# A change to a kernel

A Trainium2 kernel in raw Bass. Each change is traced through the code before it is run; then its result is given, and at the end why.

## The inputs

From the reference program:

~~~python
D_MODEL = 1024
BATCH = 1
SEQ = 512
DEPTH = 2
DEC_BATCH = 8
DEC_SEQ = 1
PAST_LEN = 4096
PAGE_SIZE = 128
N_EVEN = (DEPTH + 1) // 2
N_ODD = DEPTH // 2
POOL_WINDOWS = (2, 4, 8, 16)
POOL_GROUPS = len(POOL_WINDOWS)
POOL_WIDTH = D_MODEL // 2
POOL_GW = POOL_WIDTH // POOL_GROUPS
POOL_BUF = max(POOL_WINDOWS) - 1
MLSTM_HEADS = 4
MLSTM_WIDTH = D_MODEL // 2
MLSTM_HEAD_DIM = MLSTM_WIDTH // MLSTM_HEADS
MLSTM_CHUNK = 128
MIX_WIDTH = POOL_WIDTH + MLSTM_WIDTH
IN_AB = POOL_WIDTH + 4 * MLSTM_WIDTH + 2 * MLSTM_HEADS
S5_GROUP_WIDTH = 16
S5_GROUPS = D_MODEL // S5_GROUP_WIDTH
S5_STATE = 64
S5_CHUNK = 128
S5_DT_MIN = 1e-3
S5_DT_MAX = 1e-1
MOE_GROUPS = 4
MOE_EXPERTS_PER_GROUP = 8
MOE_EXPERTS = MOE_GROUPS * MOE_EXPERTS_PER_GROUP
MOE_TOP_K = 2
MOE_HIDDEN = 256
RMS_EPS = 1e-6
kernel_name = 'hybrid_pool_mlstm_s5_hmoe_step'
~~~

The reference program's inputs, by name, type and shape:

~~~text
x_prompt: float32 [1, 512, 1024]
x_sample: float32 [8, 1, 1024]
state_pool: float32 [1, 8, 15, 512]
state_mlstm_c: float32 [1, 8, 4, 128, 128]
state_mlstm_n: float32 [1, 8, 4, 128]
state_mlstm_m: float32 [1, 8, 4]
state_s5_re: float32 [1, 8, 64, 64]
state_s5_im: float32 [1, 8, 64, 64]
norm_mix: float32 [2, 1024]
norm_ffn: float32 [2, 1024]
norm_final: float32 [1024]
w_in_ab: float32 [1, 1024, 2568]
b_gates: float32 [1, 8]
pool_w: float32 [1, 4, 128, 128]
pool_scale: float32 [1, 512]
w_out_ab: float32 [1, 1024, 1024]
s5_lam_re: float32 [1, 64, 64]
s5_lam_im: float32 [1, 64, 64]
s5_log_step: float32 [1, 64]
s5_b_re: float32 [1, 64, 64, 16]
s5_b_im: float32 [1, 64, 64, 16]
s5_c_re: float32 [1, 64, 16, 64]
s5_c_im: float32 [1, 64, 16, 64]
s5_d: float32 [1, 1024]
w_glu: float32 [1, 1024, 2048]
moe_w_group: float32 [2, 1024, 4]
moe_b_group: float32 [2, 4]
moe_w_expert: float32 [2, 1024, 32]
moe_b_expert: float32 [2, 32]
moe_w_gate: float32 [2, 32, 1024, 256]
moe_w_up: float32 [2, 32, 1024, 256]
moe_w_down: float32 [2, 32, 256, 1024]
~~~

## The kernel

This version passes the check below. Parts that the changes do not touch are left out, as marked.

~~~python
from contextlib import ExitStack
from math import pi
import numpy as np
import concourse.bass as bass
from concourse import mybir
F32 = mybir.dt.float32
I32 = mybir.dt.int32
ALU = mybir.AluOpType
ACT = mybir.ActivationFunctionType
AX = mybir.AxisListType.X
P = 128
D = 1024
KC = D // P
SEQ = 512
NS = 8
NT = SEQ + NS
TILES = SEQ // P
ROWS = [P] * TILES + [NS]
# ... lines 19 to 28 left out
E = 32
CAP = 64
ROUNDS = -(-NT // CAP)
EP = E // 2
# ... lines 33 to 40 left out
for _name, _n in [("ident", P), ("before", P), ("ones", P), ("causal", P), ("window", 4 * NS),
# ... lines 42 to 46 left out
def constants():
# ... lines 48 to 54 left out
    put("ones", np.ones((P, P), np.float32))
# ... lines 56 to 104 left out
ORDER = (0, 1, 2, TILES, TILES - 1)
# ... lines 106 to 109 left out
ROUTED += [("tr", 4), ("pos", 3), ("lg", 4), ("pos", 4), ("total", 0)]
def routed(l, *job):
    return len(ROUTED) * l + ROUTED.index(job) + 1
# ... lines 113 to 141 left out
def bass_hybrid_step(nc, T):
    ctx = ExitStack()
    with ctx:
        sems = {}
        def sem(name):
            if name not in sems:
                sems[name] = ctx.enter_context(nc.semaphore(name))
            return sems[name]
        arena = ctx.enter_context(nc.sbuf_tensor("arena", [P, ARENA], F32))
        idx_list = ctx.enter_context(nc.sbuf_tensor("idx_list", [P, EP], I32))
        idx_dest = ctx.enter_context(nc.sbuf_tensor("idx_dest", [P, EP], I32))
        idx_now = ctx.enter_context(nc.sbuf_tensor("idx_now", [P, 4], I32))
        idx_back = ctx.enter_context(nc.sbuf_tensor("idx_back", [P, 10], I32))
        most = ctx.enter_context(nc.sbuf_tensor("most", [P, 2], I32))
# ... lines 156 to 176 left out
        ident, before, ones, causal = const("ident"), const("before"), const("ones"), const("causal")
        X = place(X_AT, 5, D)
# ... lines 179 to 193 left out
        ohw, ids, ohp = small(5, 2, E), small(5, 2, E), small(5, 2, E)
        first, me, hit = small(E), small(E), small(2, E)
        OH, PRE, both = small(5, E), small(5, E), small(E)
# ... lines 197 to 200 left out
        cntmax = small(1)
# ... lines 202 to 212 left out
        WL = small(EP)
        empty = small(EP)
# ... lines 215 to 265 left out
        OHR = [[place(A + 17536 + P * q, P) for q in range(10)],
# ... lines 267 to 335 left out
        def tile_rows(a, i):
            return a[0:ROWS[i], i, :]
# ... lines 338 to 344 left out
        def first_slots(step, g, l, k):
            t = ORDER[k]
            n = ROWS[t]
# ... lines 348 to 350 left out
            for j in range(2):
                hot = OHR[l][5 * j + t][0:n].rearrange("p (e s) -> p e s", e=2)
# ... lines 353 to 363 left out
        def combined_order(l):
            return range(5) if l else ORDER
# ... lines 366 to 382 left out
        def list_slot(l, b):
            return role(l, ROWS_ROLE)[:, b, 0:E]
        def total_slot(l):
            return role(l, SMALL_ROLE)[:, 0, P:P + E]
# ... lines 387 to 390 left out
        def _(sp):
# ... lines 392 to 479 left out
            def experts(l):
                def turns(r):
                    def pair(p, i):
                        n = 2 * p + E * r
                        for s in range(2):
                            sp.wait_ge(sem(f"gu_done_{l}"), n + s + 1)
                            load_gate_up(l, 2 * (p + SLOTS[l]) + s, i, s)
                        for b in range(2):
                            sp.wait_ge(sem(f"down_done_{l}"), n + b + 1)
                            load_down(l, p + SLOTS[l], i, b)
                    if not isinstance(r, int):
# ... lines 491 to 494 left out
                    if l == 0 or not isinstance(r, int):
# ... lines 496 to 500 left out
                    if l == 0:
                        with sp.Fori(0, EP - 1) as p:
                            pair(p, 0)
                    else:
                        with sp.Fori(0, 4) as k:
                            for i in range(3):
                                pair(3 * k + i, i)
                        pair(12, 0)
# ... lines 509 to 514 left out
                for k, t in enumerate(combined_order(l)):
                    for j in range(2):
                        at = NT * j + P * t
                        load(YG[l][t][j][0:ROWS[t]], yd[l][at:at + ROWS[t]], f"yg_in_{t}")
                    if l and k == 0:
                        load(GB, T["norms"][4], "norm_in")
                sp.wait_ge(sem("most_ready"), l + 1)
                n = sp.value_load(most[0:1, l:l + 1], min_val=0, max_val=NT)
                with sp.If(n > CAP):
                    with sp.Fori(1, ROUNDS) as r:
# ... lines 525 to 542 left out
            sp.wait_ge(sem("v_ready"), EP)
# ... lines 544 to 571 left out
            sp.wait_ge(sem("routed"), routed(1, "main", 4))
            for s in range(2):
                load_gate_up(1, 4 + s, 2, s)
            sp.wait_ge(sem("routed"), routed(1, "lg", 4))
# ... lines 576 to 589 left out
        def _(pe):
# ... lines 591 to 602 left out
            for i in range(5):
                n = ROWS[i]
# ... lines 605 to 686 left out
            numerator(0)
            project(19)
            numerator(1)
            numerator(2)
            for g in range(4):
                pe.wait_ge(sem("pool_mixed"), g + 1)
                ring.wait_free(pe, "pw", g)
                o = slot("pw", g)
                for b in range(2):
                    mm = pe.matmul(o[:, b, 0:HALF], PW[:, g], DT[:, g, b * HALF:(b + 1) * HALF], start=True, stop=True)
                full(mm)
            numerator(3)
            for c in range(TILES):
                ring.wait_emptied(pe, "num", c)
                ring.wait_free(pe, "hT", c)
                o = slot("hT", c)
                transposes(("hT", c), [(o[:, 0, h * P:(h + 1) * P], HM[:, c, h]) for h in range(H)])
            pe.wait_ge(sem("w_out_in"), 16)
            for g in range(4):
                ring.wait_emptied(pe, "pw", g)
            ring.wait_emptied(pe, "hT", TILES - 1)
            def sample_product(o, x, w):
                for k0 in range(0, KC, 4):
                    for b in range(2):
                        for q in range(4):
                            kc = k0 + q
# ... lines 713 to 718 stand in the diff
                    assert ROUTED[emitted[0]] == job
                    emitted[0] += 1
                    mm.then_inc(sem("routed"), 1)
                def first_use(n):
                    ring.wait_emptied(pe, *ROLES[l][n])
                def main(k, *between):
                    if k < 2:
                        first_use(k)
                    else:
                        pe.wait_ge(sem("x_tile"), 10 * l + k - 1)
                    o = main_slot(l, k)
                    i = ORDER[k]
                    if i == TILES:
                        if l == 0:
                            pe.wait_ge(sem("mlstm_parts"), 4)
                        done(sample_product(o, x, w), "main", k)
                        return
                    for q in range(4):
                        b, k0 = q // 2, 4 * (q % 2)
                        if k == 0:
                            w_ready(q)
                        for kc in range(k0, k0 + 4):
                            mm = pe.matmul(o[:, b, :], tokens_of(kc, i), w[:, kc, b * 512:(b + 1) * 512],
                                           start=kc == 0, stop=kc == KC - 1)
                        if q < len(between):
                            for what, kk in between[q]:
                                what(kk)
                    done(mm, "main", k)
                def transpose(k):
                    i = ORDER[k]
                    n = ROWS[i]
# ... lines 750 to 753 left out
                    pe.wait_ge(sem("x_tile"), 10 * l + k + 1)
                    o = role(l, ROWS_ROLE)
                    for kc in range(KC):
                        mm = pe.transpose(o[:, kc // 4, (kc % 4) * P:(kc % 4) * P + n], X[0:n, i, kc * P:(kc + 1) * P],
                                          ident[0:n, 0:n])
                    done(mm, "tr", k)
                def logits(k):
                    n = ROWS[ORDER[k]]
                    if k == 0:
                        first_use(SMALL_ROLE)
                    else:
                        pe.wait_ge(sem("lg_read"), 5 * l + k)
                    pe.wait_ge(sem("tr_copied"), 5 * l + k + 1)
                    o = role(l, SMALL_ROLE)
                    for kc in range(KC):
                        mm = pe.matmul(o[0:n, 0, 0:36], HTB[l][k % 2][:, kc, 0:n], WR[l][:, kc], start=kc == 0,
                                       stop=kc == KC - 1)
                    done(mm, "lg", k)
                def position(k):
                    t = ORDER[k]
                    n = ROWS[t]
                    pe.wait_ge(sem("chosen"), 5 * l + k + 1)
                    if k in (1, 2):
                        pe.wait_ge(sem("ranked"), 5 * l + 1)
                    o = pos_slot(l, k)[0:n]
                    mm = pe.matmul(o, before[0:n, 0:n], OH[0:n, t], start=True, stop=k == 0)
                    if k:
# ... lines 781 to 793 stand in the diff
                main(3)
                main(4, [(transpose, 2)], [(logits, 2), (transpose, 3)], [(logits, 3), (position, 1), (position, 2)])
# ... lines 796 to 827 stand in the diff
                    kc = 4 * b + q
                    mm = pe.transpose(ps[:, b, q * P:(q + 1) * P], XG[l][half][:, kc * P:(kc + 1) * P], ident)
                mm.then_inc(sem(f"xt_done_{l}"), 1)
            def experts(l):
                def turns(r):
                    if not isinstance(r, int):
                        pe.wait_ge(sem(f"lists_{l}"), 3 * r + 1)
                        for b, what in enumerate((ids, ohw)):
                            for q in range(10):
                                mm = pe.matmul(ps[:, b, 0:E], OHR_AGAIN[l][q], what[:, q % 5, q // 5], start=q == 0,
                                               stop=q == 9)
                            mm.then_inc(sem(f"list_done_{l}"), 1)
                    if isinstance(r, int):
                        pe.wait_ge(sem("most_ready"), l + 1)
                    else:
                        pe.wait_ge(sem(f"lists_{l}"), 3 * r + 3)
                    pe.sem_inc(sem("marks"), 1)
                    def tokens(p, half, b):
                        pe.wait_ge(sem(f"xg_in_{l}_{half}"), 8 * (p - half) + 128 * r + 16 * half)
                        transpose_tokens(l, half, b)
                    def hidden(p, s):
                        pe.wait_ge(sem(f"act_ready_{l}"), 2 * p + E * r + s + 3)
                        pe.transpose(ps[:, 4 + s, 0:P], ACTB[l][s], ident).then_inc(sem(f"at_done_{l}"), 1)
                    def loads(i):
                        return -(-(EP - i) // SLOTS[l])
                    def down(p, i, lap):
                        pe.wait_ge(sem(f"at_ready_{l}"), 2 * p + E * r + 2)
                        pe.wait_ge(sem(f"y_ready_{l}"), 2 * p + E * r + 2)
                        for b in range(2):
                            if l == 0:
                                pe.wait_ge(sem(f"wd_in_{l}_{b}"), 16 * lap + 256 * r + 16)
                            elif b == 0:
                                pe.wait_ge(sem(f"wd_in_{l}_{i}"), 32 * lap + 32 * loads(i) * r + 32)
                            for f in range(2):
                                for s in range(2):
                                    mm = pe.matmul(ps[CAP * s:CAP * s + CAP, 6 + b, :], AT[l][s][:, CAP * f:CAP * f + CAP],
                                                   WD[l][i][b][:, 2 * s + f], start=f == 0, stop=f == 1)
                            mm.then_inc(sem(f"down_done_{l}"), 1)
                    def pair(p, half, i, lap, follows=True):
                        for s in range(2):
                            pe.wait_ge(sem(f"wgu_in_{l}_{i}_{s}"), 16 * lap + 16 * loads(i) * r + 16)
                            pe.wait_ge(sem(f"xt_ready_{l}"), 2 * p + E * r + 2)
                            for kc in range(KC):
                                for f in range(2):
                                    mm = pe.matmul(ps[CAP * f:CAP * f + CAP, 2 + s, 0:256],
                                                   XT[l][:, kc, CAP * s:CAP * s + CAP],
# ... lines 874 to 879 stand in the diff
                                mm = pe.transpose(pick_slot(t), PICK[l][:, t], ident)
                            mm.then_inc(sem("picks_by_pe"), 1)
                        for s in range(2):
                            hidden(p, s)
                            if follows:
                                tokens(p + 1, 1 - half, s)
                        down(p, i, lap)
                        if l == 0 and isinstance(r, int):
                            pe.wait_ge(sem("v_ready"), p + 1)
                            pe.wait_ge(sem("m_copied"), p + 1)
                            for j in range(2):
                                for ri in range(2):
                                    mm = pe.transpose(ps[:, 4 + j, P * (1 + ri):P * (2 + ri)],
                                                      (VR, VI)[ri][half][:, j].rearrange("p l c -> p (l c)"),
                                                      ident)
                            mm.then_inc(sem("m_turned"), 1)
                    if not isinstance(r, int):
# ... lines 897 to 903 stand in the diff
                            pe.wait_ge(sem("most_ready"), l + 1)
                            most_rows = pe.value_load(most[0:1, l:l + 1], min_val=0, max_val=NT)
# ... lines 906 to 914 stand in the diff
                        for p in range(12, EP):
                            pair(p, p % 2, p % 3, p // 3, follows=p < EP - 1)
                    if isinstance(r, int):
                        order = combined_order(l)
                        def stored(k):
                            t = order[k]
                            pe.wait_ge(sem(f"yg_in_{t}"), 32 * l + 32)
                            m = ROWS[t]
                            for b in range(2):
                                pe.matmul(last_slot(k)[0:m, b, :], ident[0:m, 0:m],
                                          YG[l][t][1][0:m, 512 * b:512 * b + 512], start=True, stop=False)
                        def picked(k):
                            t = order[k]
                            m = ROWS[t]
                            for b in range(2):
                                mm = pe.matmul(last_slot(k)[0:m, b, :], PICK[l][:, t, 0:m], YL[l][:, b], start=False, stop=True)
                            mm.then_inc(sem("picks_by_pe"), 1)
                        pe.wait_ge(sem("picks_by_act"), 2 * l + 1)
                        stored(0)
                        pe.wait_ge(sem(f"y_ready_{l}"), E + 2)
                        pe.wait_ge(sem("picks_by_act"), 2 * l + 2)
                        picked(0)
                        for k in range(1, 5):
                            if k == 3 and l == 0:
                                pe.wait_ge(sem("m_copied"), 17)
                            if k == 4:
                                pe.wait_ge(sem(f"combined_{l}"), 1)
# ... lines 942 to 951 left out
                with pe.If(n > CAP):
                    drained()
                    with pe.Fori(1, ROUNDS) as r:
# ... lines 955 to 1037 left out
            def glu(i, kcs=range(KC)):
                o = slot("gl", 0, i)
                n = ROWS[i]
# ... lines 1041 to 1104 left out
        def _(act):
            a = nc.scalar
            chain = [0]
            def step(ins):
                chain[0] += 1
                ins.then_inc(sem("act_steps"), 1)
                act.wait_ge(sem("act_steps"), chain[0])
# ... lines 1112 to 1198 left out
            def router(l, gate):
                n = 2 * l + 1
                def squares(k):
# ... lines 1202 to 1204 left out
                    tile_squares(act, n, ORDER[k], HB[l][k % 3], k)
                def turned(k):
                    act.wait_ge(sem("routed"), routed(l, "tr", k))
                    m = ROWS[ORDER[k]]
# ... lines 1209 to 1211 left out
                def normal(k):
                    i = ORDER[k]
# ... lines 1214 to 1217 left out
                    act.dma_start(hd[i * P:i * P + ROWS[i], :], buf[0:ROWS[i]]).then_inc(sem("h_out"), 16)
# ... lines 1219 to 1227 left out
                for k in range(2):
                    gate(k)
                    look_at(k)
                    tile_root(act, n, ORDER[k], k)
# ... lines 1232 to 1234 left out
                tile_root(act, n, ORDER[2], 2)
                look_at(3)
                normal(2)
                tile_root(act, n, ORDER[3], 3)
# ... lines 1239 to 1245 left out
                tile_root(act, n, ORDER[4], 4)
                normal(4)
                act.wait_ge(sem("softmax_args"), l + 1)
# ... lines 1249 to 1253 left out
            def experts(l):
                def turns(r):
                    if isinstance(r, int):
                        step(a.activation(warm, ident[:, 0:1], ACT.Silu))
                    act.sem_inc(sem("marks"), 1)
                    def pair(p, last=False):
                        n = 2 * p + E * r
                        for s in range(2):
                            act.wait_ge(sem(f"gu_done_{l}"), n + s + 1)
                            act.wait_ge(sem(f"act_ready_{l}"), n + 2)
                            a.activation(SIL[l][s], ps[:, 2 + s, 0:P], ACT.Silu).then_inc(sem(f"silu_{l}"), 1)
                        if last:
                            act.wait_ge(sem("picks_by_pe"), 6 * l + 1)
                            step(a.copy(PICK[l][:, 0:4].rearrange("p t n -> p (t n)"), ps[:, 0, :]))
                            a.copy(PICK[l][:, 4], pick_slot(4)).then_inc(sem("picks_by_act"), 1)
                            act.wait_ge(sem(f"y_out_{l}_1"), 112)
                            act.wait_ge(sem(f"down_done_{l}"), E)
                            a.activation(YL[l][:, 1], ps[:, 7, :], ACT.Copy, scale=WL[:, EP - 1:EP]
                                         ).then_inc(sem("picks_by_act"), 1)
                    with act.Fori(0, EP - 1) as p:
                        pair(p)
                    if isinstance(r, int):
                        act.wait_ge(sem("most_ready"), l + 1)
                        most_rows = act.value_load(most[0:1, l:l + 1], min_val=0, max_val=NT)
                    pair(EP - 1, isinstance(r, int))
                    act.sem_inc(sem("marks"), 1)
                    if isinstance(r, int):
# ... lines 1281 to 1283 left out
                if l == 0:
                    act.wait_ge(sem("v_ready"), EP)
                    act.wait_ge(sem("m_turned"), EP + 2)
# ... lines 1287 to 1296 left out
                with act.If(n > CAP):
                    with act.Fori(1, ROUNDS) as r:
# ... lines 1299 to 1308 left out
                    if l == 0:
                        done = [14]
                        def again(ins):
                            done[0] += 1
                            ins.then_inc(sem(f"rounds_done_{l}"), 1)
                            act.wait_ge(sem(f"rounds_done_{l}"), done[0])
# ... lines 1315 to 1368 left out
            def gate(ch, k):
                i = ORDER[k] if ch else k
# ... lines 1371 to 1376 left out
                elif ch:
                    act.wait_ge(sem("routed"), routed(1, "main", k))
# ... lines 1379 to 1382 left out
                a.activation(SIG[q % 2][0:ROWS[i]], src, ACT.Sigmoid).then_inc(sem("sig_ready"), 1)
# ... lines 1384 to 1388 left out
        def _(dve):
            v = nc.vector
            chain = [0]
            def step(ins):
                chain[0] += 1
                ins.then_inc(sem("dve_steps"), 1)
                dve.wait_ge(sem("dve_steps"), chain[0])
# ... lines 1396 to 1406 left out
            def ht_out(i):
                take(dve, "ht", i)
                n = ROWS[i]
# ... lines 1410 to 1529 left out
            step(v.tensor_reduce(sden[:, 4:8], prod, AX, ALU.add))
# ... lines 1531 to 1568 left out
            def choose(l, k):
                t = ORDER[k]
                n = ROWS[t]
                one = slice(t, t + 1)
                dve.wait_ge(sem("routed"), routed(l, "lg", k))
                v.scalar_tensor_tensor(LG[0:n, t], role(l, SMALL_ROLE)[0:n, 0, 0:36], rstd[0:n, one], BR[l][0:n],
                                       ALU.mult, ALU.add).then_inc(sem("lg_read"), 1)
                dve.wait_ge(sem("lg_read"), 5 * l + k + 1)
                gl, el = LG[0:n, t, 0:4], LG[0:n, t, 4:36]
                step(v.tensor_reduce(gmax[0:n, one], gl, AX, ALU.max))
                stt(gfirst[0:n], gl, gmax[0:n, one], const("revg")[0:n], ALU.is_equal, ALU.mult)
                step(v.tensor_reduce(gtop[0:n], gfirst[0:n], AX, ALU.max))
# ... lines 1581 to 1583 left out
                for j, top in enumerate((m1, m2)):
                    step(v.tensor_reduce(top[0:n, one], me[0:n], AX, ALU.max))
                    stt(first[0:n], me[0:n], top[0:n, one], const("reve")[0:n], ALU.is_equal, ALU.mult)
                    step(v.tensor_reduce(ET[0:n, j, one], first[0:n], AX, ALU.max))
# ... lines 1588 to 1590 left out
                v.tensor_tensor(OH[0:n, t], ohp[0:n, t, 0], ohp[0:n, t, 1], ALU.add).then_inc(sem("chosen"), 1)
                dve.wait_ge(sem("chosen"), 5 * l + k + 1)
                if k:
                    tt(both if k == 4 else PRE[:, k + 1], PRE[:, k] if k > 1 else OH[:, ORDER[0]], OH[:, t], ALU.add)
                tokid = const("tokid")[0:n].rearrange("p (j t) -> p t j", j=2)[:, t]
                tt(ids[0:n, t], ohp[0:n, t], spread(tokid, E), ALU.mult)
            def rank(l, k):
                t = ORDER[k]
                n = ROWS[t]
                dve.wait_ge(sem("routed"), routed(l, "pos", max(k, 2) if k else 0))
                tt(hit[0:n], ohp[0:n, t], spread_mid(pos_slot(l, k)[0:n], 2), ALU.mult)
                step(v.tensor_reduce(RK[0:n, :, t], hit[0:n], AX, ALU.add))
                ts(OHR[l][t][0:n], const("iota")[0:n], RK[0:n, 0, t:t + 1], None, ALU.is_equal)
                v.tensor_scalar(OHR[l][5 + t][0:n], const("iota")[0:n], RK[0:n, 1, t:t + 1], None, ALU.is_equal
                                ).then_inc(sem("ranked"), 1)
                dve.wait_ge(sem("ranked"), 5 * l + k + 1)
            def recip(l, k):
                i = ORDER[k]
# ... lines 1609 to 1611 left out
            def variance(l, k):
                tile_variance(dve, 2 * l + 1, ORDER[k], k)
            def mixed(k):
                i = ORDER[k]
                dve.wait_ge(sem("routed"), routed(0, "main", k))
                n = ROWS[i]
# ... lines 1618 to 1632 left out
            def sample_of_mlstm():
                dve.wait_ge(sem("kb_in"), 48)
                tt(KB, KB, CS, ALU.mult)
                step(v.tensor_reduce(rs, KB, AX, ALU.add))
                tt(MIX[:, H:2 * H, SEQ:NT], rs.rearrange("p (n h) -> p h n", h=H), Zo[:, :, SEQ:NT], ALU.mult)
                dve.sem_inc(sem("mlstm_parts"), 1)
            def router(l, produce):
# ... lines 1640 to 1642 left out
                choose(l, 0)
                produce(1)
                if l == 0:
                    sample_of_mlstm()
                variance(l, 1)
                recip(l, 1)
                choose(l, 1)
                rank(l, 0)
                produce(2)
                variance(l, 2)
                produce(3)
                recip(l, 2)
                choose(l, 2)
                variance(l, 3)
                recip(l, 3)
                choose(l, 3)
                produce(4)
                dve.sem_inc(sem("x_mixed"), 1)
                rank(l, 1)
                rank(l, 2)
                variance(l, 4)
                rank(l, 3)
                recip(l, 4)
                choose(l, 4)
                tt(gexp, LG[:, :, 0:4], spread(gmax, 4), ALU.subtract)
                tt(dexp, m2, m1, ALU.subtract)
                dve.sem_inc(sem("softmax_args"), 1)
# ... lines 1670 to 1675 stand in the diff
                ts(dsum, dexp, 1.0, None, ALU.add)
                step(v.reciprocal(dsum, dsum))
                tt(pw_[:, 0], dsum, gw, ALU.mult)
                tt(pw_[:, 1], pw_[:, 0], dexp, ALU.mult)
                for j in range(2):
                    tt(ohw[:, :, j], ohp[:, :, j], spread(pw_[:, j], E), ALU.mult)
                dve.sem_inc(sem("weighted"), 1)
# ... lines 1683 to 1692 stand in the diff
                ts(EID, ET, -float(CAP), float(E * CAP), ALU.mult, ALU.add)
                dve.wait_ge(sem(f"list_done_{l}"), 2)
                of_pairs(WL, list_slot(l, 1), step)
                dve.sem_inc(sem(f"lists_{l}"), 1)
            def tokens_out(l, n, b):
                dve.wait_ge(sem(f"xt_done_{l}"), n + b + 5)
                v.tensor_tensor(XT[l][:, 4 * b:4 * b + 4], ps[:, b, :].rearrange("p (k t) -> p k t", k=4),
                                spread(GK[:, l, 4 * b:4 * b + 4], P), ALU.mult).then_inc(sem(f"xt_ready_{l}"), 1)
            def of_pairs(out, src, step):
                step(v.tensor_copy(out[0:CAP], src[0:CAP, 0:E:2]))
                step(v.tensor_copy(out[CAP:P], src[CAP:P, 1:E:2]))
            def rows_of_lists(l, src, step):
                held, second = hit[:, 0, 0:EP], hit[:, 1, 0:EP]
                of_pairs(held, src, step)
                step(v.tensor_scalar(empty, held, 0.0, 65536.0, ALU.is_equal, ALU.mult))
                step(v.tensor_scalar(second, held, NT + 0.5, -float(NT), ALU.is_gt, ALU.mult))
                step(v.scalar_tensor_tensor(held, held, -1.0, empty, ALU.add, ALU.add))
                step(v.tensor_tensor(idx_list[:, :], held, second, ALU.add))
                return held, second
            def experts(l):
                def lists_again(r):
                    n = 26
                    def lstep(ins, k):
                        ins.then_inc(sem(f"list_steps_{l}"), 1)
                        dve.wait_ge(sem(f"list_steps_{l}"), n * r + k - n)
                    at = [17]
                    def nstep(ins):
# ... lines 1720 to 1742 left out
                def turns(r):
                    if not isinstance(r, int):
                        lists_again(r)
                    def pair(p, k, half, follows, last=False):
                        n = 2 * p + E * r
                        for s in range(2):
                            dve.wait_ge(sem(f"silu_{l}"), n + s + 1)
                            v.tensor_tensor(ACTB[l][s], SIL[l][s], ps[:, 2 + s, P:2 * P], ALU.mult
                                            ).then_inc(sem(f"act_ready_{l}"), 1)
                        for s in range(2):
                            dve.wait_ge(sem(f"at_done_{l}"), n + s + 1)
                            v.tensor_copy(AT[l][s], ps[:, 4 + s, 0:P]).then_inc(sem(f"at_ready_{l}"), 1)
                        if follows:
                            for b in range(2):
                                tokens_out(l, n + 2, b)
                        if last:
                            dve.wait_ge(sem(f"y_out_{l}_1"), 112)
                            dve.wait_ge(sem(f"down_done_{l}"), E - 1)
                            v.tensor_scalar(YL[l][:, 0], ps[:, 6, :], WL[:, EP - 1:EP], None, ALU.mult
                                            ).then_inc(sem(f"y_ready_{l}"), 2)
                        else:
                            if not (isinstance(k, int) and isinstance(r, int) and k + r == 0):
                                gone = 16 * k + 128 * r
                                if half and not isinstance(r, int):
                                    gone = gone - 16
                                dve.wait_ge(sem(f"y_out_{l}_{half}"), gone)
                            w = WL[:, bass.ds(p, 1)].broadcast_to((P, 512))
                            for b in range(2):
                                dve.wait_ge(sem(f"down_done_{l}"), n + b + 1)
                                v.tensor_tensor(YE[l][half][:, 512 * b:512 * b + 512], ps[:, 6 + b, :], w, ALU.mult
                                                ).then_inc(sem(f"y_ready_{l}"), 1)
                        if l == 0 and isinstance(r, int):
                            dve.wait_ge(sem("m_turned"), p + 3)
                            v.tensor_copy(M[:, bass.ds(2 * p, 2)].rearrange("p j r n -> p j (r n)"),
                                          ps[:, 4:6, P:3 * P]).then_inc(sem("m_copied"), 1)
                    if not isinstance(r, int):
                        for s in range(2):
                            tokens_out(l, E * r, s)
                    if isinstance(r, int):
# ... lines 1782 to 1790 left out
                    for half in range(2):
                        pair(half, 0, half, True)
                    with dve.Fori(1, E // 4 - 1) as k:
                        for half in range(2):
                            pair(2 * k + half, k, half, True)
                    if isinstance(r, int):
                        dve.wait_ge(sem("most_ready"), l + 1)
                        most_rows = dve.value_load(most[0:1, l:l + 1], min_val=0, max_val=NT)
                    pair(E // 2 - 2, E // 4 - 1, 0, True)
                    pair(E // 2 - 1, E // 4 - 1, 1, False, isinstance(r, int))
                    if isinstance(r, int):
                        nn_ = 2 * l + 2
                        order = combined_order(l)
                        def add_stored(k):
                            t = order[k]
                            m = ROWS[t]
                            dve.wait_ge(sem(f"yg_in_{t}"), 32 * l + 32)
                            step(v.tensor_tensor(X[0:m, t, :], X[0:m, t, :], YG[l][t][0][0:m], ALU.add))
                        def add_last(k):
                            t = order[k]
                            m = ROWS[t]
# ... lines 1812 to 1845 left out
                with dve.If(n > CAP):
                    with dve.Fori(1, ROUNDS) as r:
# ... lines 1848 to 1944 left out
            def gated(ch, k):
                i = ORDER[k] if ch else k
                q = 5 * ch + k
                n = ROWS[i]
                if ch:
                    dve.wait_ge(sem("routed"), routed(1, "main", k))
# ... lines 1951 to 1983 left out
        def _(pool):
            g_ = nc.gpsimd
            chain = [0]
            def step(ins):
                chain[0] += 1
                ins.then_inc(sem("pool_steps"), 1)
                pool.wait_ge(sem("pool_steps"), chain[0])
# ... lines 1991 to 2069 left out
            def experts(l):
                pool.wait_ge(sem("x_tile"), 10 * l + 5)
                for k in range(4):
                    pool.wait_ge(sem("ranked"), 5 * l + k + 1)
                    first_slots(step, g_, l, k).then_inc(sem("first_held"), 1)
                    pool.wait_ge(sem("first_held"), 5 * l + k + 1)
                pool.wait_ge(sem("kz_out"), 48)
                pool.wait_ge(sem("h_out"), 80 * l + 80)
                def matrices(p, half, t):
                    done = [0]
                    def mul_add(out, a, b, c, d, op, tmp):
                        for o, x, y, f in ((out, a, b, ALU.mult), (tmp, c, d, ALU.mult), (out, out, tmp, op)):
                            done[0] += 1
                            g_.tensor_tensor(o, x, y, f).then_inc(sem("matrix_steps"), 1)
                            pool.wait_ge(sem("matrix_steps"), 12 * t + done[0])
# ... lines 2085 to 2099 left out
                def turns(r):
                    pool.wait_ge(sem(f"lists_{l}"), 3 * r + 2)
                    pool.sem_inc(sem("marks"), 1)
                    def gather(p, half):
                        t = p + 16 * r
                        now = idx_now[:, half:half + 1]
                        pool.wait_ge(sem(f"xt_done_{l}"), 2 * t + 2)
                        pool.sem_inc(sem("marks"), 1)
                        g_.tensor_copy(now, idx_list[:, bass.ds(p, 1)]).then_inc(sem(f"idx_{l}"), 1)
                        pool.wait_ge(sem(f"idx_{l}"), t)
                        pool.sem_inc(sem("marks"), 1)
                        g_.indirect_dma_start(out=XG[l][half], out_offset=None, in_=hd,
                                              in_offset=bass.IndirectOffsetOnAxis(ap=now, axis=0),
                                              bounds_check=NT - 1, oob_is_err=False
                                              ).then_inc(sem(f"xg_in_{l}_{half}"), 16)
                    def scatter(p, half):
                        now = idx_now[:, 2 + half:3 + half]
                        pool.wait_ge(sem(f"y_ready_{l}"), 2 * p + E * r + 4)
                        pool.sem_inc(sem("marks"), 1)
                        g_.tensor_copy(now, idx_dest[:, bass.ds(p, 1)]).then_inc(sem(f"idx_dest_{l}"), 1)
                        pool.wait_ge(sem(f"idx_dest_{l}"), p + EP * r + (1 if isinstance(r, int) else 0))
                        pool.sem_inc(sem("marks"), 1)
                        g_.indirect_dma_start(out=yd[l], out_offset=bass.IndirectOffsetOnAxis(ap=now, axis=0),
                                              in_=YE[l][half], in_offset=None,
                                              bounds_check=2 * NT - 1, oob_is_err=False
                                              ).then_inc(sem(f"y_out_{l}_{half}"), 16)
                    def build(p, half):
                        if l == 0 and isinstance(r, int):
                            matrices(p, half, p)
# ... lines 2129 to 2134 stand in the diff
                        pool.wait_ge(sem("stored"), 16 * 7)
                        pool.wait_ge(sem("s5_in"), 96)
                        step(g_.tensor_scalar(CIN[1], CIN[1], -1.0, None, ALU.mult))
                    build(0, 0)
# ... lines 2139 to 2149 stand in the diff
                        scatter(EP - 1, 1)
                        for s in range(2):
                            pool.wait_ge(sem(f"y_out_{l}_{s}"), 128 * r + 128 - 16 * s)
                        pool.sem_inc(sem("marks"), 1)
                        for j in range(2):
                            if j:
                                pool.wait_ge(sem(f"more_in_{l}"), 160 * r - 80)
                                pool.sem_inc(sem("marks"), 1)
                            for t in range(5):
                                m = ROWS[t]
                                g_.indirect_dma_start(out=X[0:m, t], out_offset=None, in_=yd[l],
                                                      in_offset=bass.IndirectOffsetOnAxis(
                                                          ap=idx_back[0:m, 5 * j + t:5 * j + t + 1], axis=0),
                                                      bounds_check=2 * NT - 1, oob_is_err=False, compute_op=ALU.add
                                                      ).then_inc(sem(f"more_in_{l}"), 16)
                    if isinstance(r, int):
                        return most_rows
                n = turns(0)
                with pool.If(n > CAP):
                    if l == 0:
                        pool.wait_ge(sem("pad_ready"), 1)
                    with pool.Fori(1, ROUNDS) as r:
                        with pool.If(n > r * CAP):
                            turns(r)
                    pool.wait_ge(sem(f"rounds_done_{l}"), 14)
            experts(0)
            pool.wait_ge(sem("xt_done_0"), E + 4)
# ... lines 2177 to 2192 left out
def kernel(**inputs):
# ... lines 2194 to 2209 left out
    down = n["moe_w_down"].reshape(2, EP, 4, P, 2, 512).transpose(0, 4, 1, 3, 2, 5)
# ... lines 2211 to 2256 left out
~~~

## The check

Each version is built for the chip and then run in the instruction-level simulator with its race detector on. The run must end, and the outputs must be finite and agree with the reference within bounds. A version can fail by a data race, a semaphore race, a deadlock, NaN or inf, wrong values, a read of memory that it has not written, or a refusal by the build. The simulator fills memory that was never written with NaN and refuses most reads of bytes that still belong to an earlier tile.

## Change 1, to the kernel above

~~~diff
--- before.py
+++ after.py
@@ -713,6 +713,13 @@
                             mm = pe.matmul(o[32 * q:32 * q + NS, b, :], x[:, kc, SEQ:NT],
                                            w[:, kc, b * 512:(b + 1) * 512], start=k0 == 0, stop=k0 == KC - 4)
                 return mm
+            def list_part(l, b, k):
+                t = ORDER[k]
+                n = ROWS[t]
+                for j in range(2):
+                    mm = pe.matmul(list_slot(l, b), OHR[l][5 * j + t][0:n], (ids, ohw)[b][0:n, t, j],
+                                   start=k + j == 0, stop=k == 4 and j == 1)
+                return mm
             def router(l, x, tokens_of, w, w_ready):
                 emitted = [0]
                 def done(mm, *job):
@@ -781,13 +788,6 @@
                         mm = pe.matmul(o, ones[:, 0:n], PRE[:, k] if k > 1 else OH[:, ORDER[0]], start=False, stop=True)
                     if k != 1:
                         done(mm, "pos", k)
-                def list_part(b, k):
-                    t = ORDER[k]
-                    n = ROWS[t]
-                    for j in range(2):
-                        mm = pe.matmul(list_slot(l, b), OHR[l][5 * j + t][0:n], (ids, ohw)[b][0:n, t, j],
-                                       start=k + j == 0, stop=k == 4 and j == 1)
-                    return mm
                 main(0)
                 main(1, [(transpose, 0)], [(logits, 0)])
                 main(2, [(transpose, 1)], [(logits, 1)], [(position, 0)])
@@ -796,32 +796,34 @@
                 transpose(4)
                 position(3)
                 logits(4)
-                for k in range(4):
-                    pe.wait_ge(sem("ranked"), 5 * l + k + 1)
-                    list_part(0, k)
-                position(4)
                 def first_rows(k, b):
                     t = ORDER[k]
                     n = ROWS[t]
                     return pe.matmul(main_slot(l, 0)[:, b, :], HELD[l][0:n, k], X[0:n, t, 512 * b:512 * b + 512],
                                      start=k == 0, stop=k == 4)
-                pe.wait_ge(sem("first_held"), 5 * l + 4)
                 for k in range(4):
+                    pe.wait_ge(sem("first_held"), 5 * l + k + 1)
                     for b in range(2):
                         first_rows(k, b)
+                position(4)
+                pe.wait_ge(sem("softmax_args"), l + 1)
+                done(pe.matmul(total_slot(l), ones, both, start=True, stop=True), "total", 0)
+                pe.wait_ge(sem("ranked"), 5 * l + 4)
+                for k in range(2):
+                    list_part(l, 0, k)
                 pe.wait_ge(sem("first_held"), 5 * l + 5)
                 for b in range(2):
                     first_rows(4, b).then_inc(sem("first_rows"), 1)
-                mm = list_part(0, 4)
+                for k in range(2, 5):
+                    mm = list_part(l, 0, k)
                 mm.then_inc(sem(f"list_done_{l}"), 1)
-                pe.wait_ge(sem("lg_read"), 5 * l + 5)
-                done(pe.matmul(total_slot(l), ones, both, start=True, stop=True), "total", 0)
                 for b in range(2):
                     pe.wait_ge(sem("first_copied"), 2 * l + b + 1)
                     transpose_tokens(l, 0, b)
+            def weight_lists(l):
                 pe.wait_ge(sem("weighted"), l + 1)
                 for k in range(5):
-                    mm = list_part(1, k)
+                    mm = list_part(l, 1, k)
                 mm.then_inc(sem(f"list_done_{l}"), 1)
             def transpose_tokens(l, half, b):
                 for q in range(4):
@@ -874,6 +876,8 @@
                                                    WGU[l][i][s][:, kc, 256 * f:256 * f + 256],
                                                    start=kc == 0, stop=kc == KC - 1)
                             mm.then_inc(sem(f"gu_done_{l}"), 1)
+                            if isinstance(r, int) and isinstance(p, int) and p + s == 0:
+                                weight_lists(l)
                         if isinstance(r, int) and not follows:
                             pe.wait_ge(sem("picks_made"), l + 1)
                             for t in range(5):
@@ -897,7 +901,9 @@
                         for s in range(2):
                             tokens(0, 0, s)
                     if l == 0:
-                        with pe.Fori(0, EP // 2 - 1) as k:
+                        for half in range(2):
+                            pair(half, half, 0, half)
+                        with pe.Fori(1, EP // 2 - 1) as k:
                             for half in range(2):
                                 pair(2 * k + half, half, 0, 2 * k + half)
                         if isinstance(r, int):
@@ -906,9 +912,10 @@
                         pair(EP - 2, 0, 0, EP - 2)
                         pair(EP - 1, 1, 0, EP - 1, follows=False)
                     else:
-                        with pe.Fori(0, 2) as k:
-                            for q in range(6):
-                                pair(6 * k + q, q % 2, q % 3, 2 * k + q // 3)
+                        for q in range(6):
+                            pair(q, q % 2, q % 3, q // 3)
+                        for q in range(6, 12):
+                            pair(q, q % 2, q % 3, q // 3)
                         if isinstance(r, int):
                             pe.wait_ge(sem("most_ready"), l + 1)
                             most_rows = pe.value_load(most[0:1, l:l + 1], min_val=0, max_val=NT)
@@ -1670,6 +1677,10 @@
                 rank(l, 4)
                 dve.wait_ge(sem("first_held"), 5 * l + 4)
                 first_slots(step, v, l, 4).then_inc(sem("first_held"), 1)
+                dve.wait_ge(sem("routed"), routed(l, "total", 0))
+                step(v.tensor_reduce(cntmax, total_slot(l), AX, ALU.max))
+                step(v.tensor_copy(most[:, l:l + 1], cntmax))
+                dve.sem_inc(sem("most_ready"), 1)
                 dve.wait_ge(sem("softmax_exps"), l + 1)
                 step(v.tensor_reduce(gsum, gexp, AX, ALU.add))
                 step(v.reciprocal(gw, gsum))
@@ -1683,10 +1694,6 @@
                 dve.wait_ge(sem(f"list_done_{l}"), 1)
                 held, second = rows_of_lists(l, list_slot(l, 0), step)
                 dve.sem_inc(sem(f"lists_{l}"), 2)
-                dve.wait_ge(sem("routed"), routed(l, "total", 0))
-                step(v.tensor_reduce(cntmax, total_slot(l), AX, ALU.max))
-                step(v.tensor_copy(most[:, l:l + 1], cntmax))
-                dve.sem_inc(sem("most_ready"), 1)
                 for b in range(2):
                     tokens_out(l, 0, b)
                 step(v.tensor_copy(idx_dest[:, :], held))
@@ -2129,6 +2136,7 @@
                     if not isinstance(r, int):
                         gather(0, 0)
                     gather(1, 1)
+                    gather(2, 0)
                     pool.wait_ge(sem(f"lists_{l}"), 3 * r + 3)
                     pool.sem_inc(sem("marks"), 1)
                     if l == 0 and isinstance(r, int):
@@ -2139,11 +2147,15 @@
                     if isinstance(r, int):
                         pool.wait_ge(sem("most_ready"), l + 1)
                         most_rows = pool.value_load(most[0:1, l:l + 1], min_val=0, max_val=NT)
-                    with pool.Fori(0, EP // 2 - 1) as k:
+                    with pool.Fori(0, EP // 2 - 2) as k:
                         for p, half in ((2 * k + 1, 1), (2 * k + 2, 0)):
-                            gather(p + 1, 1 - half)
+                            gather(p + 2, half)
                             scatter(p - 1, 1 - half)
                             build(p, half)
+                    gather(EP - 1, 1)
+                    for p in (EP - 3, EP - 2):
+                        scatter(p - 1, (p - 1) % 2)
+                        build(p, p % 2)
                     scatter(EP - 2, 0)
                     build(EP - 1, 1)
                     if not isinstance(r, int):
~~~

### Trace

1. The diff in order.
 - `list_part` becomes a function of `l` outside `router`; same operands.
 - PE tail of `router`: `first_rows` k = 0..3 wait on `first_held` one at a time and precede `position(4)`. The total matmul moves ahead of the lists and waits on `softmax_args`. List 0 comes in two pieces.
 - The list 1 matmuls become `weight_lists`, called in `pair(0)` after `gu_done` 1.
 - The l = 0 and l = 1 PE loops are peeled.
 - DVE: the total read and `most_ready` move ahead of the softmax.
 - Pool: `gather(2, 0)` is added, the loop gathers p + 2, and the tail is unrolled.

2. Who writes `both` before the moved total? `choose(l,4)` writes it by `tt(both ...)`, then come gexp, dexp and `dve.sem_inc(sem("softmax_args"), 1)`. The helper's body is left out, but the file uses step and tt interchangeably for dependent operations. `softmax_args >= l+1` therefore covers `both`, and also the last logits read from the total's bank, because `lg_read` 5l+5 is awaited in the same `choose`. The emitted order pos 4, total 0 still matches `ROUTED`, so the assert holds.

3. Can DVE deadlock at its earlier total wait? By then DVE has done `rank(l,4)`, which needs only `position(4)`, and raised `first_held` to 5l+5. PE's total needs `first_held` 5l+4 (Pool) and `softmax_args` (DVE, earlier). Nothing cycles.

4. Are HELD and X ready for the earlier `first_rows`? Pool raises `first_held` one k at a time and awaits each; DVE's fifth waits for 5l+4. Count 5l+k+1 thus means slice k is written. Pool starts with `x_tile >= 10l+5`, so X is finished and the last main result has been read. The main slot is free of main results.

5. Does `first_rows` now meet a rank read in its own bank? Count 5l+1 implies only rank 0, so DVE may be reading positions 1 to 3 while PE writes `main_slot(l,0)`. The text of `pos_slot` is left out; the passing code bounds it. Positions 0 to 2 are issued inside main(2) and main(4), with mains in alternate slots, and share a bank guarded by `ranked`. They cannot share the main slots. Position 3 follows transpose 4, which awaits `x_tile` 10l+5, so it could sit in a main role. It does not await `tr_copied`, so it is not in the rows role, and logits(4) following it unguarded excludes the logits bank. Role 0 or role 1 remains. The old code awaited `first_held` 5l+4 before the first row, so it does not exclude role 0. This stays a residual risk.

6. Does the total collide with rank 4's read? The old total came after `first_held` 5l+5, hence after rank 4. The new one may overlap it. Position 4 would have to be in the logits bank to collide. Its slot is left out too; positions 0 to 2 are shown outside that bank, and nothing printed puts 4 in it.

7. Does splitting list 0 harm accumulation? Its start is at k + j = 0, its stop at k = 4. Between the pieces only `first_rows(4, b)` runs, in the main role. The Trainium skill's PSUM page says a start clears bits only over its own bank and quadrants; list 0 is in rows-role bank 0. k = 0, 1 follow `ranked` 5l+4, k = 2, 3 too, and k = 4 follows `first_held` 5l+5, after rank 4. ids are written in choose.

8. Trace `weight_lists`. PE awaits `xt_ready` 2 before the first gate-up. DVE reaches `tokens_out(l, 0, b)` after list_done 1 and before awaiting list_done 2, so no cycle. `weighted` was raised before that. Then PE makes list 1, list_done becomes 2, DVE reads WL, raises lists to 3 and enters its pairs. PE's later `hidden(0,0)` waits for `act_ready` 3, which DVE raises only after the WL read, so a bank 4 to 7 reuse is ordered. Banks 2 and 3 were already written by pair 0 in the old code with no wait on the WL read, and banks 0 and 1 beside the list 0 read; the lists are in neither. ACT's Silu of bank 2 can overlap list 1 in another bank. ACT writes SIL while PE reads OHR; the printed lines place no overlap between them.

9. Is it called exactly once? `isinstance(r,int) and isinstance(p,int) and p + s == 0`: only pair 0, s = 0, in turn 0. Rounds r > 0 use `OHR_AGAIN` as before.

10. Peeled loops. l = 0: p = 0, 1, then k = 1..6 gives 2..13, then 14 and 15. l = 1: q = 0..11 has laps 0,0,0,1,...,3; the old 2k + q//3 gives 0,1 then 2,3. Same slots and laps.

11. Run Pool in turn 0. `gather(1,1)`: t = 1, xt_done >= 4, idx 1. `gather(2,0)`: t = 2, xt_done >= 6, meaning both transposes of XG half 0 are done (xt_done 5 and 6, as `tokens_out` waits). idx reaches 2. Loop k = 0..5: gathers 3..14, scatters 0..11, builds 1..12. Then gather 15, scatters 12, 13, builds 13, 14, scatter 14, build 15. Each once, parities right. Reusing `idx_now` for t is guarded because xt_done 2t + 2 implies gather t - 2 landed.

12. Can the earlier gathers deadlock? gather(p+2) needs the transposes of p, made in PE's pair(p-1) before its down. That pair needs pair(p-2) finished, hence v_ready p-1 from build(p-2), already issued. DVE's pair(p-2) needs scatter(p-4), also issued. p = 1: gather 3 needs xt_done 8 from pair 0, which needs gather 1. p = 13: gather 15 needs the transposes of 13, in pair 12, though Pool has built 12 already. The last DVE wait, `y_out` half 1 at 112, is seven scatters, 1 to 13, issued before build 14. In round r, gather(2,0) waits for 32r + 6; PE makes that after lists 3r + 3, which DVE raises in a left-out part, with gather 1 standing before it as earlier.

13. Semaphore counts at PE: `tokens(2,0)` waits for 8*2 = 16 on half 0, the first gather there; `tokens(1,1)` waits for 16 on half 1. Only one gather per half is in flight, since each next one needs the preceding transposes. No mixed counts.

14. Weighing: queues, counts and data producers hold. The riskiest new access is `first_rows` 0 beside ranks 1 to 3; step 5 rules out their bank for positions 1 and 2 but only narrows position 3, and the slot of position 4 beside the total is similar. No printed line shows a fault, so the forecast is a pass, with a PSUM bank conflict as the main alternative.

Verdict before the run: it passes the check (chance of passing: 75 in 100).

### Result

The version passed the check. It also gave the right result on a Trainium2 chip.

## Why change 1 passed

A near version failed with a data race:

~~~text
RaceCondition: Single-core race (core 0)
READ(arena) without proper synchronization with prior op WRITE(arena) which is DVE instruction #294, but this READ is only synchronized with DVE instructions through #293.
Prior Instruction I-7174 : DVE TensorTensor wait:S[chosen]>=5 out=[dt.float32@arena_set+9892:[[52992, 128], [1, 32]]] in=[dt.float32@arena_set+9860:[[52992, 128], [1, 32]], dt.float32@arena_set+9668:[[52992, 128], [1, 32]]] op=AluOpType.add  update:S[dve_steps]++1
[cut]
~~~

From that version to this one:

~~~diff
--- before.py
+++ after.py
@@ -807,5 +807,5 @@
                         first_rows(k, b)
                 position(4)
-                pe.wait_ge(sem("lg_read"), 5 * l + 5)
+                pe.wait_ge(sem("softmax_args"), l + 1)
                 done(pe.matmul(total_slot(l), ones, both, start=True, stop=True), "total", 0)
                 pe.wait_ge(sem("ranked"), 5 * l + 4)
~~~

The change moves the total matmul, which reads `both`, ahead of the fifth `first_held` wait. In the kernel before the change, `pe.wait_ge(sem("first_held"), 5 * l + 5)` preceded it. DVE raises that count only after `choose(l, 4)` and `rank(l, 4)`, so `both` was finished and the weak `lg_read` wait did no harm.

In `choose`, `lg_read` is raised by the first operation. `chosen`, which `position(4)` awaits, is raised by the OH add. The add into `both` comes after both of them. `softmax_args` is raised after that add, gexp and dexp.

The near version kept `lg_read` at the moved place. Its message names a DVE TensorTensor add behind `wait:S[chosen]>=5` that writes 32 floats from two 32-float inputs and updates `dve_steps`. That is the add into `both` for l = 0. The reader is not named; it is likely the total matmul.

The deciding rule comes from the code's signal order and from the message: a wait covers only what its signaller had finished, or had itself waited for, before it signalled. The PSUM skill page adds that a sequencer increment is no completion signal. `softmax_args` is such an increment. It serves because `step` waits on `dve_steps` before going on, and the message shows the add updating `dve_steps`; the body of `tt` is left out.

The trace in hindsight. The forecast was right. Step 2 decided it: it asked who writes `both` and closed that with `softmax_args`. It did not say that `lg_read` alone would fall short, and step 14 ranked another access as riskiest. Step 2 rested on the left-out body of `tt`; steps 5 and 6 on the left-out `pos_slot` and `main_slot`; step 8 on the left-out placement of SIL; step 12 on left-out DVE code for later rounds. The run reported no PSUM bank conflict for the doubts of steps 5 and 6 and no race on SIL, in the paths it ran; the chip result was right as well. Whether the test reached the rounds beyond the first is not shown.

To carry over. When an instruction moves ahead of a wait, take each operand it reads, find its last write, and check that a remaining wait is signalled after that write finishes, since an earlier signal from the same helper may precede it.
